# Gate spreading: eight-bank ring, separate gate ring, later PSUM evacuation and a new split of the one-hot work

A Trainium2 kernel in raw Bass, reviewed for correctness before it was run.

## The reference

~~~python
import math
import jax, jax.numpy as jnp
from jax import lax
import numpy as np
D_MODEL = 1024
BATCH = 1
SEQ = 512
DEPTH = 2
SB_HEADS = 8
SB_HEAD_DIM = 64
D_SB = SB_HEADS * SB_HEAD_DIM
MLA_HEADS = 8
MLA_NOPE_DIM = 64
MLA_ROPE_DIM = 32
MLA_QK_DIM = MLA_NOPE_DIM + MLA_ROPE_DIM
MLA_V_DIM = 64
MLA_Q_RANK = 256
MLA_KV_RANK = 128
D_MLA_OUT = MLA_HEADS * MLA_V_DIM
ROPE_THETA = 10000.0
D_MIX = D_SB + D_MLA_OUT
D_IN = 3 * D_SB + MLA_Q_RANK + MLA_KV_RANK + MLA_ROPE_DIM
Q_BLOCK = 128
PEER_HEADS = 8
PEER_N_KEYS = 128
PEER_N_EXPERTS = PEER_N_KEYS * PEER_N_KEYS
PEER_KEY_DIM = 256
PEER_HALF = PEER_KEY_DIM // 2
PEER_TOPK = 16
TOKEN_CHUNK = 128
DEEPNORM_ALPHA = (2.0 * DEPTH) ** 0.25
DEEPNORM_BETA = (8.0 * DEPTH) ** -0.25
LN_EPS = 1e-5
RMS_EPS = 1e-6
kernel_name = "hymba_sb_mla_peer_deepnorm"
def layer_norm(x, g, b):
    xf = x.astype(jnp.float32)
    mu = jnp.mean(xf, axis=-1, keepdims=True)
    var = jnp.mean(jnp.square(xf - mu), axis=-1, keepdims=True)
    return ((xf - mu) * lax.rsqrt(var + LN_EPS) * g + b).astype(x.dtype)
def rms_norm(x, g):
    xf = x.astype(jnp.float32)
    return (xf * lax.rsqrt(jnp.mean(jnp.square(xf), axis=-1, keepdims=True) + RMS_EPS) * g).astype(x.dtype)
def apply_rope(x, cos, sin):
    half = x.shape[-1] // 2
    x1, x2 = x[..., :half], x[..., half:]
    return jnp.concatenate([x1 * cos - x2 * sin, x2 * cos + x1 * sin], axis=-1).astype(x.dtype)
def stick_breaking_attention(q, k, v):
    S, d = q.shape[2], q.shape[3]
    scale = 1.0 / math.sqrt(d)
    outs = []
    for i in range(S // Q_BLOCK):
        q0, end = i * Q_BLOCK, (i + 1) * Q_BLOCK
        z = jnp.einsum('bhqd,bhkd->bhqk', q[:, :, q0:end], k[:, :, :end]).astype(jnp.float32) * scale
        t_idx = q0 + jnp.arange(Q_BLOCK)[:, None]
        s_idx = jnp.arange(end)[None, :]
        causal = s_idx < t_idx
        log_1m = jnp.where(causal, jax.nn.log_sigmoid(-z), 0.0)
        tail = lax.cumsum(log_1m, axis=3, reverse=True) - log_1m
        w = jnp.where(causal, jnp.exp(jax.nn.log_sigmoid(z) + tail), 0.0)
        outs.append(jnp.einsum('bhqk,bhkd->bhqd', w.astype(v.dtype), v[:, :, :end]))
    return jnp.concatenate(outs, axis=2)
def causal_softmax_attention(q, k, v):
    S, d = q.shape[2], q.shape[3]
    scale = 1.0 / math.sqrt(d)
    outs = []
    for i in range(S // Q_BLOCK):
        q0, end = i * Q_BLOCK, (i + 1) * Q_BLOCK
        s = jnp.einsum('bhqd,bhkd->bhqk', q[:, :, q0:end], k[:, :, :end]).astype(jnp.float32) * scale
        causal = jnp.arange(end)[None, :] <= (q0 + jnp.arange(Q_BLOCK)[:, None])
        p = jax.nn.softmax(jnp.where(causal, s, -jnp.inf), axis=-1)
        outs.append(jnp.einsum('bhqk,bhkd->bhqd', p.astype(v.dtype), v[:, :, :end]))
    return jnp.concatenate(outs, axis=2)
def hybrid_mixer(x, w_in, g_cq, w_uq, g_ckv, w_ukv, w_o, cos, sin):
    B, S, _ = x.shape
    h = x @ w_in
    cuts = [D_SB, 2 * D_SB, 3 * D_SB, 3 * D_SB + MLA_Q_RANK, 3 * D_SB + MLA_Q_RANK + MLA_KV_RANK]
    sb_q, sb_k, sb_v, c_q, c_kv, k_r = jnp.split(h, cuts, axis=-1)
    def heads(t, n):
        return t.reshape(B, S, n, -1).transpose(0, 2, 1, 3)
    o_sb = stick_breaking_attention(heads(sb_q, SB_HEADS), heads(sb_k, SB_HEADS), heads(sb_v, SB_HEADS))
    o_sb = o_sb.transpose(0, 2, 1, 3).reshape(B, S, D_SB)
    q = (rms_norm(c_q, g_cq) @ w_uq).reshape(B, S, MLA_HEADS, MLA_QK_DIM)
    q_nope, q_rope = q[..., :MLA_NOPE_DIM], q[..., MLA_NOPE_DIM:]
    q_rope = apply_rope(q_rope, cos[:, None, :], sin[:, None, :])
    k_rope = apply_rope(k_r, cos, sin)
    kv = (rms_norm(c_kv, g_ckv) @ w_ukv).reshape(B, S, MLA_HEADS, MLA_NOPE_DIM + MLA_V_DIM)
    k_nope, v_mla = kv[..., :MLA_NOPE_DIM], kv[..., MLA_NOPE_DIM:]
    q_full = jnp.concatenate([q_nope, q_rope], axis=-1)
    k_full = jnp.concatenate([k_nope, jnp.broadcast_to(k_rope[:, :, None, :], (B, S, MLA_HEADS, MLA_ROPE_DIM))], axis=-1)
    o_mla = causal_softmax_attention(q_full.transpose(0, 2, 1, 3), k_full.transpose(0, 2, 1, 3), v_mla.transpose(0, 2, 1, 3))
    o_mla = o_mla.transpose(0, 2, 1, 3).reshape(B, S, D_MLA_OUT)
    return jnp.concatenate([o_sb, o_mla], axis=-1) @ w_o
def peer_ffn(x, w_q, sub_keys, u_tab, v_tab):
    B, S, D = x.shape
    K = PEER_TOPK
    q = (x @ w_q).reshape(B, S, PEER_HEADS, 2, PEER_HALF)
    scores = jnp.einsum('bshcd,hcnd->bshcn', q, sub_keys).astype(jnp.float32)
    s_half, i_half = lax.top_k(scores, K)
    cand = (s_half[..., 0, :, None] + s_half[..., 1, None, :]).reshape(B, S, PEER_HEADS, K * K)
    s_top, c_idx = lax.top_k(cand, K)
    e_idx = (jnp.take_along_axis(i_half[..., 0, :], c_idx // K, axis=-1) * PEER_N_KEYS
             + jnp.take_along_axis(i_half[..., 1, :], c_idx % K, axis=-1))
    gate = jax.nn.softmax(s_top, axis=-1)
    n_chunks = (B * S) // TOKEN_CHUNK
    xs = x.reshape(n_chunks, TOKEN_CHUNK, D)
    idx = e_idx.reshape(n_chunks, TOKEN_CHUNK, PEER_HEADS * K)
    gs = gate.reshape(n_chunks, TOKEN_CHUNK, PEER_HEADS * K).astype(x.dtype)
    def chunk(args):
        xc, ic, gc = args
        u = jnp.take(u_tab, ic, axis=0)
        a = gc * jax.nn.gelu(jnp.einsum('td,tkd->tk', xc, u), approximate=False)
        v = jnp.take(v_tab, ic, axis=0)
        return jnp.einsum('tk,tkd->td', a, v)
    return lax.map(chunk, (xs, idx, gs)).reshape(B, S, D)
def setup_inputs(seed: int = 0) -> dict:
    key = jax.random.key(seed)
    ks = jax.random.split(key, 16)
    f32 = jnp.float32
    nrm = lambda k, shape: jax.random.normal(k, shape, f32)
    x = nrm(ks[0], (BATCH, SEQ, D_MODEL))
    col_scale = jnp.concatenate([jnp.ones((2 * D_SB,), f32), jnp.full((D_SB,), DEEPNORM_BETA, f32),
                                 jnp.ones((D_IN - 3 * D_SB,), f32)])
    w_in = nrm(ks[1], (DEPTH, D_MODEL, D_IN)) * D_MODEL ** -0.5 * col_scale
    g_cq = 1.0 + 0.02 * nrm(ks[2], (DEPTH, MLA_Q_RANK))
    w_uq = nrm(ks[3], (DEPTH, MLA_Q_RANK, MLA_HEADS * MLA_QK_DIM)) * MLA_Q_RANK ** -0.5
    g_ckv = 1.0 + 0.02 * nrm(ks[4], (DEPTH, MLA_KV_RANK))
    kv_scale = jnp.concatenate([jnp.ones((MLA_NOPE_DIM,), f32), jnp.full((MLA_V_DIM,), DEEPNORM_BETA, f32)])
    w_ukv = (nrm(ks[5], (DEPTH, MLA_KV_RANK, MLA_HEADS, MLA_NOPE_DIM + MLA_V_DIM)) * MLA_KV_RANK ** -0.5
             * kv_scale).reshape(DEPTH, MLA_KV_RANK, MLA_HEADS * (MLA_NOPE_DIM + MLA_V_DIM))
    w_o = nrm(ks[6], (DEPTH, D_MIX, D_MODEL)) * D_MIX ** -0.5 * DEEPNORM_BETA
    ln1_g = 1.0 + 0.02 * nrm(ks[7], (DEPTH, D_MODEL))
    ln1_b = 0.02 * nrm(ks[8], (DEPTH, D_MODEL))
    peer_wq = nrm(ks[9], (DEPTH, D_MODEL, PEER_HEADS * PEER_KEY_DIM)) * D_MODEL ** -0.5
    peer_keys = nrm(ks[10], (DEPTH, PEER_HEADS, 2, PEER_N_KEYS, PEER_HALF)) * PEER_HALF ** -0.5
    peer_u = nrm(ks[11], (DEPTH, PEER_N_EXPERTS, D_MODEL)) * D_MODEL ** -0.5
    peer_v = nrm(ks[12], (DEPTH, PEER_N_EXPERTS, D_MODEL)) * DEEPNORM_BETA
    ln2_g = 1.0 + 0.02 * nrm(ks[13], (DEPTH, D_MODEL))
    ln2_b = 0.02 * nrm(ks[14], (DEPTH, D_MODEL))
    return {"x": x, "w_in": w_in, "g_cq": g_cq, "w_uq": w_uq, "g_ckv": g_ckv, "w_ukv": w_ukv,
            "w_o": w_o, "ln1_g": ln1_g, "ln1_b": ln1_b, "peer_wq": peer_wq, "peer_keys": peer_keys,
            "peer_u": peer_u, "peer_v": peer_v, "ln2_g": ln2_g, "ln2_b": ln2_b}
def reference(x, w_in, g_cq, w_uq, g_ckv, w_ukv, w_o, ln1_g, ln1_b, peer_wq, peer_keys,
              peer_u, peer_v, ln2_g, ln2_b):
    S = x.shape[1]
    pos = jnp.arange(S, dtype=jnp.float32)
    inv_freq = ROPE_THETA ** (-jnp.arange(0, MLA_ROPE_DIM, 2, dtype=jnp.float32) / MLA_ROPE_DIM)
    ang = pos[:, None] * inv_freq[None, :]
    cos, sin = jnp.cos(ang), jnp.sin(ang)
    for l in range(DEPTH):
        mix = hybrid_mixer(x, w_in[l], g_cq[l], w_uq[l], g_ckv[l], w_ukv[l], w_o[l], cos, sin)
        x = layer_norm(DEEPNORM_ALPHA * x + mix, ln1_g[l], ln1_b[l])
        ffn = peer_ffn(x, peer_wq[l], peer_keys[l], peer_u[l], peer_v[l])
        x = layer_norm(DEEPNORM_ALPHA * x + ffn, ln2_g[l], ln2_b[l])
    return x
_drawn_inputs = setup_inputs
def setup_inputs(seed=0):
    import zlib
    import numpy as np
    out = dict(_drawn_inputs(seed))
    spreads = {}
    factors = {'g_cq': 7.889, 'g_ckv': 5.46}
    for name, (base, spread) in spreads.items():
        noise = np.random.default_rng([zlib.crc32(name.encode()), seed]).standard_normal(out[name].shape)
        drawn = base * np.exp(spread * noise) if base else spread * noise
        out[name] = __import__('jax').numpy.asarray(drawn.astype(out[name].dtype))
    for name, factor in factors.items():
        out[name] = (out[name] * factor).astype(out[name].dtype)
    return out
~~~

## The kernel before

This version passed the check below.

Parts that the change does not touch are left out, as marked.

~~~python
import math
from contextlib import ExitStack, contextmanager
import numpy as np
import concourse.bass as bass
from concourse import mybir
F32 = mybir.dt.float32
F32R = mybir.dt.float32r
U32 = mybir.dt.uint32
ALU = mybir.AluOpType
ACT = mybir.ActivationFunctionType
AX_X = mybir.AxisListType.X
P = 128
DEPTH = 2
S = 512
D = 1024
NT = S // P
ND = D // P
HALF = D // 2
HD = 64
PAIRS = 4
D_SB = 512
Q_RANK = 256
KV_RANK = 128
ROPE = 32
QK = HD + ROPE
LATENT0 = 3 * D_SB
LATENT = Q_RANK + KV_RANK
N_KEYS = 128
P_HEADS = 8
TOPK = 16
ALPHA = (2.0 * DEPTH) ** 0.25
LN_EPS = 1e-5
RMS_EPS = 1e-6
NEG = -3.0e38
PACK = {4: 0, 3: 512, 1: 896, 2: 1024}
PACKED = 1280
SB_AT = {s: PACK[NT - s] for s in range(NT)}
LA_AT = {t: PACK[t + 1] for t in range(NT)}
class Chain:
# ... lines 40 to 46 left out
    def link_plain(self, instruction):
        self.link(instruction)
        self.eng.sem_inc(self.passed, 1)
    def turn(self, i, per):
        self.base, self.n, self.per = i * per + self.credit, 0, per
    def turned(self, count):
# ... lines 53 to 55 left out
def phase(nc, names):
    with ExitStack() as ctx:
        sems = [ctx.enter_context(nc.semaphore(n)) for n in names]
# ... lines 59 to 63 left out
CREDIT = 1
# ... lines 65 to 71 left out
def make_constants(nc, c, rope_cos, rope_sin):
    with phase(nc, ["filled", "selected", "tables_in"]) as (block, filled, selected, tables_in):
        @block.gpsimd
        def _(pool):
# ... lines 76 to 80 left out
            nc.gpsimd.iota(c.count_top[:], [[1, TOPK]], base=0, channel_multiplier=0,
                           allow_small_or_imprecise_dtypes=True)
            nc.gpsimd.memset(c.ones[:], 1.0)
            pool.wait_ge(filled, 3)
# ... lines 85 to 135 left out
def latents(nc, c, m, l, w_in, g_cq, g_ckv):
    with ExitStack() as ctx:
        w = ctx.enter_context(nc.sbuf_tensor("w_lat", [P, ND, LATENT + ROPE], F32))
        w_swap = ctx.enter_context(nc.sbuf_tensor("w_lat_swap", [P, ND, ROPE], F32))
        g = ctx.enter_context(nc.sbuf_tensor("g_lat", [P, 3], F32))
        squares = ctx.enter_context(nc.sbuf_tensor("lat_squares", [P, NT, Q_RANK], F32))
        stat = ctx.enter_context(nc.sbuf_tensor("lat_stat", [P, 2, 2 * NT], F32))
        normed = ctx.enter_context(nc.sbuf_tensor("lat_normed", [P, NT, LATENT], F32))
        rot = ctx.enter_context(nc.sbuf_tensor("lat_rot", [P, S], F32))
        names = ["w_in_", "projected", "roped", "squared", "rooted", "dve_chain", "norm_done", "turned"]
        with phase(nc, names) as (block, loaded, projected, roped, squared, rooted, chain, norm_done, turned):
# ... lines 147 to 149 left out
            def _(sp):
# ... lines 151 to 153 left out
                sp.dma_start(g[:, 0:2], g_cq[bass.ds(l, 1)].rearrange("o (c p) -> p (o c)", p=P),
                             allow_slow_non_contiguous=True).then_inc(loaded, 16)
                sp.dma_start(g[:, 2:3], g_ckv[bass.ds(l, 1)].rearrange("o (c p) -> p (o c)", p=P),
                             allow_slow_non_contiguous=True).then_inc(loaded, 16)
            @block.tensor
            def _(pe):
# ... lines 160 to 212 left out
def stick_breaking(nc, c, m, l, w_in):
    with ExitStack() as ctx:
        def sb(name, shape):
            return ctx.enter_context(nc.sbuf_tensor(name, shape, F32))
# ... lines 217 to 221 left out
        wts = sb("sb_wts", [P, 2, PACKED])
        names = ["w_here", "projected", "evacuated", "scored", "sized", "logged", "soft_done", "masked",
                 "summed", "weighed", "ready", "mixed", "stored", "act_chain", "passed"]
        with phase(nc, names) as (block, w_here, projected, evacuated, scored, sized, logged, soft_done,
                                  masked, summed, weighed, ready, mixed, stored, act_chain, passed):
            z = [c.flat[:, 1536 * e:1536 * e + PACKED] for e in range(2)]
            @block.sync
            def _(sp):
                with sp.Fori(0, PAIRS) as p:
                    sp.wait_ge(projected, p * 3 + CREDIT)
                    for n in range(3):
# ... lines 233 to 235 left out
            def _(pe):
                with pe.Fori(0, PAIRS) as p:
                    pe.wait_ge(w_here, p * 48 + 48)
                    for n in range(2):
# ... lines 240 to 244 left out
                        mm.then_inc(projected, 1)
                    pe.wait_ge(evacuated, p * 3 + 1)
                    for t in range(NT):
                        for k in range(ND):
# ... lines 249 to 251 left out
                    mm.then_inc(projected, 1)
                    pe.wait_ge(evacuated, p * 3 + 2)
                    for e in range(2):
                        for s in (0, 1, 3, 2):
                            mm = nc.tensor.matmul(cols(z[e], SB_AT[s], S - s * P),
                                                  k_[HD * e:HD * (e + 1), s * P:(s + 1) * P],
                                                  q[HD * e:HD * (e + 1), s * P:], start=s != 3, stop=False,
                                                  skip_group_check=True)
                        mm.then_inc(scored, 1)
                    for e in range(2):
                        pe.wait_ge(masked, p * 2 + e + 1)
                        for j in range(NT):
                            for s in range(j + 1):
                                out = cols(z[e], SB_AT[s] + (j - s) * P, S - j * P)
                                mm = nc.tensor.matmul(out, (c.neg_tri if s == j else c.neg_ones)[:],
                                                      cols(soft[:, e], SB_AT[j], S - j * P),
                                                      start=False, stop=s == j, skip_group_check=True)
                        mm.then_inc(summed, 1)
                    pe.wait_ge(evacuated, p * 3 + 3)
                    for e in range(2):
                        pe.wait_ge(ready, p * 2 + e + 1)
                        for s in range(NT):
                            mm = nc.tensor.matmul(c.psum[HD * e:HD * (e + 1), 7, s * P:],
                                                  v[:, s, HD * e:HD * (e + 1)],
                                                  cols(wts[:, e], SB_AT[s], S - s * P),
                                                  start=s == 0, stop=s == NT - 1, skip_group_check=True)
                    mm.then_inc(mixed, 1)
            @block.scalar
            def _(act):
                with act.Fori(0, PAIRS) as p:
                    act.wait_ge(projected, p * 3 + 1 + CREDIT)
                    nc.scalar.mul(q[:], c.psum[:, 6, :], HD ** -0.5).then_inc(evacuated, 1)
                    act.wait_ge(projected, p * 3 + 2 + CREDIT)
                    nc.scalar.copy(k_[:], c.psum[:, 7, :]).then_inc(evacuated, 1)
                    act.wait_ge(projected, p * 3 + 3 + CREDIT)
                    nc.scalar.copy(v[:].rearrange("p t n -> p (t n)"), c.psum[:, 6, :]).then_inc(evacuated, 1)
                    for e in range(2):
                        act.wait_ge(scored, p * 2 + e + 1)
# ... lines 290 to 301 left out
            def _(dve):
                with dve.Fori(0, PAIRS) as p:
                    for e in range(2):
                        dve.wait_ge(logged, p * 2 + e + 1)
# ... lines 306 to 308 left out
            def _(pool):
                for sem in (projected, stored):
                    pool.sem_inc(sem, CREDIT)
                with pool.Fori(0, PAIRS) as p:
                    for sem, done, tile in ((soft_done, masked, soft), (weighed, ready, wts)):
                        for e in range(2):
# ... lines 315 to 321 left out
def latent_attention(nc, c, m, l, w_uq, w_ukv):
    with ExitStack() as ctx:
        def sb(name, shape):
            return ctx.enter_context(nc.sbuf_tensor(name, shape, F32))
# ... lines 326 to 340 left out
        with phase(nc, names) as (block, w_here, q_made, k_made, v_made, q_out, k_out, v_out, scored, biased,
# ... lines 342 to 345 left out
            def _(sp):
                with sp.Fori(0, PAIRS) as p:
                    sp.wait_ge(v_made, p + CREDIT)
                    uq = w_uq[bass.ds(l, 1), :, bass.ds(p * 2 * QK, 2 * QK)].rearrange(
# ... lines 350 to 358 left out
            def _(pe):
                with pe.Fori(0, PAIRS) as p:
                    pe.wait_ge(w_here, p * 112 + 112)
                    pe.wait_ge(stored, p + CREDIT)
                    pe.wait_ge(turned_out, p * 2 + CREDIT)
                    for e in range(2):
# ... lines 365 to 371 left out
                        mm = nc.tensor.matmul(c.psum[0:HD, 3 * e, :], wkv[:, e, 0, :], m.lat_t[:, 2, :],
                                              start=True, stop=True)
                        mm.then_inc(k_made, 1)
                        pe.wait_ge(q_out, p * 4 + 2 * e + 2)
                    for t in range(NT):
                        mm = nc.tensor.matmul(c.psum[:, 6, t * P:(t + 1) * P], m.lat_t[:, 2, t * P:(t + 1) * P],
                                              wkv[:, :, 1, :], start=True, stop=True)
                    mm.then_inc(v_made, 1)
                    for e in range(2):
                        pe.wait_ge(k_out, p * 2 + e + 1)
                        for t in (3, 2, 0, 1):
                            mm = nc.tensor.matmul(cols(sc[e], LA_AT[t], (t + 1) * P),
                                                  q[0:QK, e, t * P:(t + 1) * P], m.k_full[0:QK, e, 0:(t + 1) * P],
                                                  start=True, stop=True)
                        mm.then_inc(scored, 1)
                    for e in range(2):
# ... lines 388 to 394 left out
                    for e in range(2):
                        pe.wait_ge(turned_out, p * 2 + e + 1 + CREDIT)
                        for s in range(NT):
                            mm = nc.tensor.matmul(c.psum[HD * e:HD * (e + 1), 7, s * P:],
                                                  v[:, s, HD * e:HD * (e + 1)],
                                                  cols(probs_t[:, e], SB_AT[s], S - s * P),
                                                  start=s == 0, stop=s == NT - 1, skip_group_check=True)
                    mm.then_inc(mixed, 1)
            @block.scalar
            def _(act):
                with act.Fori(0, PAIRS) as p:
                    for e in range(2):
                        act.wait_ge(q_made, p * 2 + e + 1)
# ... lines 408 to 427 left out
            def _(dve):
                ch = Chain(dve, chain)
                with dve.Fori(0, PAIRS) as p:
                    ch.turn(p, 8)
                    for e in range(2):
                        dve.wait_ge(q_made, p * 2 + e + 1)
# ... lines 434 to 470 left out
class Norm:
    def __init__(self, nc, ctx, name):
        def sb(part, shape):
            return ctx.enter_context(nc.sbuf_tensor(f"{name}_{part}", shape, F32))
# ... lines 475 to 477 left out
def project_out(nc, c, m, l, w_o, ln_g, ln_b):
    with ExitStack() as ctx:
        w = ctx.enter_context(nc.sbuf_tensor("w_out", [P, ND, D], F32))
# ... lines 481 to 536 left out
def route(nc, c, r, l, w_q, keys):
    with ExitStack() as ctx:
        def sb(name, shape, dt=F32):
            return ctx.enter_context(nc.sbuf_tensor(name, shape, dt))
# ... lines 541 to 543 left out
        q = sb("rt_q", [P, 2, S])
        score = sb("rt_score", [P, NT, 2, N_KEYS])
        score2 = sb("rt_score2", [P, NT, 2, N_KEYS])
        best = sb("rt_best", [P, NT, 2, TOPK])
        best_at = sb("rt_best_at", [P, NT, 2, TOPK], U32)
# ... lines 549 to 558 left out
        PER = 11
        with phase(nc, names) as (block, w_here0, w_here1, key_here, keys_turned, q_made, keys_out, q_out, scored,
# ... lines 561 to 563 left out
            def _(sp):
                with sp.Fori(0, P_HEADS) as h:
                    sp.wait_ge(keys_turned, h + CREDIT)
                    sp.dma_start(key[:], keys[bass.ds(l, 1), bass.ds(h, 1)]
# ... lines 568 to 573 left out
            def _(pool):
                nc.gpsimd.memset(hit[:], 0.0).then_inc(looked_up, 2)
                for sem, n in ((keys_turned, CREDIT), (q_made, 2), (keys_out, CREDIT), (score_out, CREDIT),
                               (chain, PER)):
                    pool.sem_inc(sem, n)
                with pool.Fori(0, P_HEADS) as h:
                    for half in range(2):
                        pool.wait_ge(hit_made, h * 2 + half + 1)
# ... lines 582 to 586 left out
            def _(pe):
                with pe.Fori(0, P_HEADS) as h:
                    pe.wait_ge(key_here, h * 16 + 16)
                    pe.wait_ge(keys_out, h + CREDIT)
# ... lines 591 to 602 left out
                    for t in range(NT):
                        for half in range(2):
                            mm = nc.tensor.matmul(c.flat[:, 2048 + (2 * t + half) * P:2048 + (2 * t + half + 1) * P],
                                                  q[:, half, t * P:(t + 1) * P], key_t[:, half, :],
                                                  start=True, stop=True)
                    mm.then_inc(scored, 1)
            @block.scalar
            def _(act):
                with act.Fori(0, P_HEADS) as h:
                    act.wait_ge(keys_turned, h + 1 + CREDIT)
                    nc.scalar.copy(key_t[:].rearrange("p c k -> p (c k)"), c.psum[:, 0, 0:2 * P]).then_inc(keys_out, 1)
# ... lines 614 to 618 left out
                    nc.scalar.copy(score[:].rearrange("p t c n -> p (t c n)"),
                                   c.flat[:, 2048:2048 + NT * 2 * N_KEYS]).then_inc(score_out, 1)
            @block.vector
            def _(dve):
                ch = Chain(dve, chain, PER, passed)
                def top16(pairs):
# ... lines 625 to 637 left out
                    ch.link_plain(ins)
                with dve.Fori(0, P_HEADS) as h:
                    ch.turn(h, PER)
                    dve.wait_ge(score_out, h + 1 + CREDIT)
                    dve.sem_inc(passed, 1)
# ... lines 643 to 662 left out
                            hit[:, half].rearrange("p t k a -> p (t k) a"),
                            part_f[:, half].rearrange("p t k -> p (t k)").unsqueeze(2).broadcast_to(
                                [P, NT * TOPK, TOPK]),
                            c.count_top[:].unsqueeze(1).broadcast_to([P, NT * TOPK, TOPK]),
                            ALU.is_equal).then_inc(hit_made, 1)
                ch.turned(P_HEADS)
                for half in range(2):
                    dve.wait_ge(looked_up, P_HEADS * 2 + half + 1)
                    nc.vector.tensor_reduce(r.index[:, half, :, P_HEADS, :], hit[:, half], AX_X, ALU.add)
def gates(nc, c, r):
    with ExitStack() as ctx:
        def sb(name, shape):
            return ctx.enter_context(nc.sbuf_tensor(name, shape, F32))
        e = sb("gt_exp", [P, NT, P_HEADS, TOPK])
        total = sb("gt_total", [P, NT * P_HEADS])
        share = sb("gt_share", [P, NT * P_HEADS])
        with phase(nc, ["dve_chain", "exped", "turned", "evacuated"]) as (block, chain, exped, turned, evacuated):
            ef = e[:].rearrange("p t h k -> p (t h) k")
            shape = [P, NT * P_HEADS, TOPK]
            @block.vector
            def _(dve):
                ch = Chain(dve, chain)
                top = r.top[:].rearrange("p t h k -> p (t h) k")
                ch.link(nc.vector.tensor_tensor(ef, top, top[:, :, 0:1].broadcast_to(shape), ALU.subtract))
                dve.wait_ge(exped, 1)
                ch.link(nc.vector.tensor_reduce(total[:], ef, AX_X, ALU.add))
                ch.link(nc.vector.reciprocal(share[:], total[:]))
                ch.link(nc.vector.tensor_tensor(ef, ef, share[:].unsqueeze(2).broadcast_to(shape), ALU.mult))
            @block.scalar
            def _(act):
                act.wait_ge(chain, 1)
                nc.scalar.activation(e[:], e[:], ACT.Exp).then_inc(exped, 1)
                for n in range(3):
                    act.wait_ge(turned, n + 1)
                    nc.scalar.copy(r.turned[:, n, :], c.psum[:, n, :]).then_inc(evacuated, 1)
            @block.tensor
            def _(pe):
                for n, tile in enumerate((r.index[:, 0, :, 1:], r.index[:, 1, :, 1:], e)):
                    if n == 2:
                        pe.wait_ge(chain, 4)
                    for t in range(NT):
                        mm = nc.tensor.transpose(c.psum[:, n, t * P:(t + 1) * P],
                                                 tile[:, t].rearrange("p h k -> p (h k)"), c.ident[:])
                    mm.then_inc(turned, 1)
def spread_gates(nc, c, r, gate_dram):
    RING = 4
    GROUPS = P // 4
    BODY = 8
    TURNS = NT * GROUPS // BODY
    ONE_HOT_BY = "PADAPADD"
    with ExitStack() as ctx:
        hot_j = ctx.enter_context(nc.sbuf_tensor("sg_hot_j", [P, RING, 4, N_KEYS], F32))
        gate_i = ctx.enter_context(nc.sbuf_tensor("sg_gate_i", [P, RING, 4, N_KEYS], F32))
        apart = ctx.enter_context(nc.sbuf_tensor("sg_apart", [P, 4, N_KEYS], F32))
        pool_j = ctx.enter_context(nc.sbuf_tensor("sg_pool_j", [P, BODY, 4], F32))
        out = [ctx.enter_context(nc.sbuf_tensor(f"sg_out{b}", [P, N_KEYS, P], F32)) for b in range(2)]
        by = {e: ONE_HOT_BY.count(e) for e in "PAD"}
        names = ["made", "hot_pool", "hot_act", "hot_dve", "staged", "apart_done", "passed", "multiplied", "evacuated",
                 "written0", "written1"]
        with phase(nc, names) as (block, made, hot_pool, hot_act, hot_dve, staged, apart_done, passed, multiplied,
                                  evacuated, *written):
            hot = {"P": hot_pool, "A": hot_act, "D": hot_dve}
            def nth(g):
                return ONE_HOT_BY[:g + 1].count(ONE_HOT_BY[g])
            @block.gpsimd
            def _(pool):
                pool.sem_inc(multiplied, RING)
                pool.sem_inc(evacuated, RING)
                pool.sem_inc(hot_pool, by["P"])
                with pool.Fori(0, TURNS) as i:
                    for g in range(BODY):
                        if ONE_HOT_BY[g] != "P":
                            continue
                        pool.wait_ge(staged, i * by["P"] + nth(g))
                        pool.wait_ge(multiplied, i * BODY + (g + 1))
                        pool.sem_inc(passed, 1)
                        for n in range(4):
                            ins = nc.gpsimd.tensor_scalar(hot_j[:, g % RING, n, :], c.count_keys[:],
                                                          pool_j[:, g, n:n + 1], None, ALU.is_equal)
                        ins.then_inc(hot_pool, 1)
            @block.vector
            def _(dve):
                with dve.Fori(0, TURNS) as i:
                    for g in range(BODY):
                        at4 = bass.ds(i * (4 * BODY) + 4 * g, 4)
                        if ONE_HOT_BY[g] == "P":
                            dve.wait_ge(hot_pool, i * by["P"] + nth(g))
                            nc.vector.tensor_copy(pool_j[:, g, :], r.turned[:, 1, at4]).then_inc(staged, 1)
                        dve.wait_ge(multiplied, i * BODY + (g + 1))
                        for n in range(4):
                            at = bass.ds(i * (4 * BODY) + (4 * g + n), 1)
                            ins = nc.vector.tensor_scalar(gate_i[:, g % RING, n, :], c.count_keys[:],
                                                          r.turned[:, 0, at], r.turned[:, 2, at],
                                                          ALU.is_equal, ALU.mult)
                        ins.then_inc(made, 1)
                        if ONE_HOT_BY[g] == "D":
                            nc.vector.tensor_tensor(
                                hot_j[:, g % RING], c.count_keys[:].unsqueeze(1).broadcast_to([P, 4, N_KEYS]),
                                r.turned[:, 1, at4].unsqueeze(2).broadcast_to([P, 4, N_KEYS]),
                                ALU.is_equal).then_inc(hot_dve, 1)
            @block.tensor
            def _(pe):
                with pe.Fori(0, TURNS) as i:
                    for g in range(BODY):
                        e = ONE_HOT_BY[g]
                        pe.wait_ge(made, i * BODY + (g + 1))
                        pe.wait_ge(hot[e], i * by[e] + (nth(g) + (by[e] if e == "P" else 0)))
                        pe.wait_ge(evacuated, i * BODY + (g + 1))
                        for n in range(4):
                            mm = nc.tensor.matmul(c.psum[:, g % RING, n * P:(n + 1) * P], hot_j[:, g % RING, n, :],
                                                  gate_i[:, g % RING, n, :], start=True, stop=True)
                        mm.then_inc(multiplied, 1)
            @block.scalar
            def _(act):
                def one_hot(i, t, g):
                    act.wait_ge(multiplied, i * BODY + (t * GROUPS + g + 1))
                    for n in range(4):
                        at = bass.ds(i * (4 * BODY) + (t * P + 4 * g + n), 1)
                        ins = nc.scalar.activation(apart[:, n, :], c.count_keys[:], ACT.Abs,
                                                   bias=r.turned[:, 1, at], scale=-1.0)
                    ins.then_inc(apart_done, 1)
                    act.wait_ge(apart_done, i * by["A"] + (t * by["A"] * GROUPS // BODY + nth(g)))
                    nc.scalar.activation(hot_j[:, g % RING], apart[:], ACT.Relu, bias=c.ones[:, 0:1],
                                         scale=-1.0).then_inc(hot_act, 1)
                for t in range(NT):
                    if t >= 2:
                        act.wait_ge(written[t % 2], 64 * (t // 2))
                    with act.Fori(0, GROUPS // BODY) as i:
                        for g in range(BODY):
                            if ONE_HOT_BY[g] == "A":
                                one_hot(i, t, g)
                            if g == 0:
                                continue
                            evacuate(nc, c, act, out[t % 2], i, t, g - 1, multiplied, evacuated, GROUPS, BODY, RING)
                        evacuate(nc, c, act, out[t % 2], i, t, BODY - 1, multiplied, evacuated, GROUPS, BODY, RING)
            @block.sync
            def _(sp):
                for t in range(NT):
                    sp.wait_ge(evacuated, (t + 1) * GROUPS + RING)
                    for q in range(4):
                        n = N_KEYS // 4
                        sp.dma_start(gate_dram[q * n:(q + 1) * n, :, t * P:(t + 1) * P].rearrange("i j t -> j i t"),
                                     out[t % 2][:, q * n:(q + 1) * n, :]).then_inc(written[t % 2], 16)
                for sem in written:
                    sp.wait_ge(sem, 64 * NT // 2)
def evacuate(nc, c, act, out, i, t, g, multiplied, evacuated, groups, body, ring):
    act.wait_ge(multiplied, i * body + (t * groups + g + 1 + ring))
    nc.scalar.copy(out[:, :, bass.ds(i * (4 * body) + 4 * g, 4)],
                   c.psum[:, g % ring, :].rearrange("p (n i) -> p i n", n=4)).then_inc(evacuated, 1)
def experts(nc, c, l, x_hi, x_lo, ffn, peer_u, peer_v, gate_dram):
    GB = 2
    BODY = 2 * GB
    TURNS = N_KEYS // BODY
    with ExitStack() as ctx:
        def sb(name, shape, dt=F32):
            return ctx.enter_context(nc.sbuf_tensor(name, shape, dt))
        u = sb("ex_u", [P, BODY, D])
        v = sb("ex_v", [P, BODY, D])
        gate = sb("ex_gate", [P, BODY, S])
        ut_hi, ut_lo = (sb(f"ex_ut_{n}", [P, 2, D], F32R) for n in ("hi", "lo"))
        v_hi, v_lo = (sb(f"ex_v_{n}", [P, 2, GB, D], F32R) for n in ("hi", "lo"))
        a_hi, a_lo = (sb(f"ex_a_{n}", [P, 2, GB, S], F32R) for n in ("hi", "lo"))
        act_out = sb("ex_act", [P, 2, S])
        a_full = sb("ex_a", [P, 2, S])
        names = ([f"u_here{s}" for s in range(BODY)] + [f"v_here{s}" for s in range(BODY)]
                 + [f"gate_here{s}" for s in range(BODY)]
                 + ["u_turned", "u_high", "u_low", "hidden", "gelued", "gated", "a_high", "a_low", "v_high", "v_low",
                    "summed", "added", "zeroed"])
        with phase(nc, names) as (block, *sems):
            u_here, v_here, gate_here = sems[0:BODY], sems[BODY:2 * BODY], sems[2 * BODY:3 * BODY]
            (u_turned, u_high, u_low, hidden, gelued, gated, a_high, a_low, v_high, v_low,
             summed, added, zeroed) = sems[3 * BODY:]
            @block.sync
            def _(sp):
                def load(i, s, first):
                    at = bass.ds(i * (BODY * P) + s * P, P) if not first else slice(s * P, (s + 1) * P)
                    key = bass.ds(i * BODY + s, 1) if not first else slice(s, s + 1)
                    if not first:
                        sp.wait_ge(u_turned, i * (2 * BODY) + (2 * (s + 1) - 2 * BODY))
                    sp.dma_start(u[:, s, :], peer_u[bass.ds(l, 1), at].rearrange("o p d -> (o p) d")
                                 ).then_inc(u_here[s], 16)
                    if not first:
                        sp.wait_ge(gated, i * BODY + (s + 1 - BODY))
                        sp.wait_ge(a_low, i * BODY + (s + 1 - BODY))
                    sp.dma_start(gate[:, s, :], gate_dram[key].rearrange("o j t -> (o j) t")
                                 ).then_inc(gate_here[s], 16)
                    if not first:
                        sp.wait_ge(v_low, i * BODY + (s + 1 - BODY))
                    sp.dma_start(v[:, s, :], peer_v[bass.ds(l, 1), at].rearrange("o p d -> (o p) d")
                                 ).then_inc(v_here[s], 16)
                for s in range(BODY):
                    load(0, s, True)
                with sp.Fori(1, TURNS) as i:
                    for s in range(BODY):
                        load(i, s, False)
            @block.tensor
            def _(pe):
                def turn_u(i, s):
                    pe.wait_ge(u_here[s], i * 16 + 16)
                    for h in range(2):
                        if not (isinstance(i, int) and s == 0):
                            pe.wait_ge(u_low, i * (2 * BODY) + (2 * s + h - 1))
                        for k in range(4):
# ... lines 866 to 868 left out
                def hide(i, s):
                    pe.wait_ge(u_low, i * (2 * BODY) + (2 * s + 2))
                    if not (isinstance(i, int) and s < 2):
                        pe.wait_ge(gelued, i * BODY + (s - 1))
                    for k in range(ND):
# ... lines 874 to 878 left out
                def add_up(i, par, part):
# ... lines 880 to 882 left out
                    for t in (2 * part, 2 * part + 1):
                        tok = slice(t * P, (t + 1) * P)
                        for h in range(2):
                            n = 2 * t + h
                            if not (isinstance(i, int) and par == 0 and n < 4):
                                pe.wait_ge(added, i * 16 + (8 * par + n - 3))
                            half = slice(h * HALF, (h + 1) * HALF)
# ... lines 890 to 894 left out
                            mm.then_inc(summed, 1)
                def turn(i, first):
                    for s, (di, par, part) in enumerate(((-1, 0, 1), (-1, 1, 0), (-1, 1, 1), (0, 0, 0))):
                        turn_u(i, s)
                        if not first or di == 0:
                            add_up(i + di, par, part)
                        hide(i, s)
                turn(0, True)
                with pe.Fori(1, TURNS) as i:
                    turn(i, False)
                add_up(TURNS - 1, 0, 1)
                add_up(TURNS - 1, 1, 0)
                add_up(TURNS - 1, 1, 1)
            def free_group(eng, i, s, first):
                if not first:
                    eng.wait_ge(summed, i * 16 + (8 * (s // GB) - 8))
            @block.scalar
            def _(act):
                def turn(i, first):
                    for s in range(BODY):
                        for h in range(2):
# ... lines 916 to 918 left out
                        act.wait_ge(v_here[s], i * 16 + 16)
                        free_group(act, i, s, first)
                        nc.scalar.copy(v_hi[:, s // GB, s % GB, :], v[:, s, :]).then_inc(v_high, 1)
                        act.wait_ge(hidden, i * BODY + (s + 1))
                        if not (first and s < 2):
                            act.wait_ge(gated, i * BODY + (s - 1))
                            act.wait_ge(a_high, i * BODY + (s - 1))
                        nc.scalar.activation(act_out[:, s % 2, :], c.psum[:, 2 + s % 2, :],
                                             ACT.Gelu).then_inc(gelued, 1)
                turn(0, True)
                with act.Fori(1, TURNS) as i:
                    turn(i, False)
            @block.gpsimd
            def _(pool):
                nc.gpsimd.memset(ffn[:], 0.0).then_inc(zeroed, 1)
                def turn(i, first):
                    for s in range(BODY):
                        pool.wait_ge(gate_here[s], i * 16 + 16)
                        pool.wait_ge(gelued, i * BODY + (s + 1))
                        if not (first and s < 2):
                            pool.wait_ge(a_low, i * BODY + (s - 1))
                        nc.gpsimd.tensor_tensor(a_full[:, s % 2, :], act_out[:, s % 2, :], gate[:, s, :],
                                                ALU.mult).then_inc(gated, 1)
                turn(0, True)
                with pool.Fori(1, TURNS) as i:
                    turn(i, False)
            @block.vector
            def _(dve):
                def add(i, first_sum):
                    for n in range(first_sum, first_sum + 4):
                        dve.wait_ge(summed, i * 16 + (n + 1))
                        at = ffn[:, (n % 8) // 2, (n % 2) * HALF:(n % 2 + 1) * HALF]
                        nc.vector.tensor_tensor(at, at, c.psum[:, 4 + n % 4, :], ALU.add).then_inc(added, 1)
                def turn(i, first):
                    for s in range(BODY):
                        for h in range(2):
                            dve.wait_ge(u_high, i * (2 * BODY) + (2 * s + h + 1))
                            at = slice(h * HALF, (h + 1) * HALF)
                            nc.vector.tensor_tensor(ut_lo[:, s % 2, at], c.psum[:, h, :],
                                                    ut_hi[:, s % 2, at].bitcast(F32), ALU.subtract).then_inc(u_low, 1)
                        if not first or s == 3:
                            add(i, 4 * s - 12)
                        dve.wait_ge(v_high, i * BODY + (s + 1))
# ... lines 962 to 973 left out
                dve.wait_ge(zeroed, 1)
                turn(0, True)
                with dve.Fori(1, TURNS) as i:
                    turn(i, False)
                for first_sum in (4, 8, 12):
                    add(TURNS - 1, first_sum)
class Tiles:
    pass
def build(nc, x, w_in, g_cq, w_uq, g_ckv, w_ukv, w_o, ln1_g, ln1_b, peer_wq, peer_keys, peer_u, peer_v,
          ln2_g, ln2_b, rope_cos, rope_sin, out, gate_dram):
    with ExitStack() as whole:
        def tile(ctx, name, shape, dt=F32):
            return ctx.enter_context(nc.sbuf_tensor(name, shape, dt))
# ... lines 987 to 992 left out
        c.neg_mask = tile(whole, "neg_mask", [P, P])
        c.count_keys = tile(whole, "count_keys", [P, N_KEYS])
        c.count_top = tile(whole, "count_top", [P, TOPK])
        c.ones = tile(whole, "ones", [P, 1])
        c.cos = tile(whole, "cos", [P, S])
        c.sin = tile(whole, "sin", [P, S])
        c.psum = whole.enter_context(nc.psum_tensor("banks", [P, 8, 512], F32))
        c.flat = c.psum[:].rearrange("p b n -> p (b n)")
        make_constants(nc, c, rope_cos, rope_sin)
        load_x(nc, c, x)
        with nc.Fori(0, DEPTH) as l:
            transpose_x(nc, c)
            with ExitStack() as ctx:
# ... lines 1006 to 1030 left out
_INS = ["x", "w_in", "g_cq", "w_uq", "g_ckv", "w_ukv", "w_o", "ln1_g", "ln1_b", "peer_wq", "peer_keys",
# ... lines 1032 to 1037 left out
def kernel(**inputs):
    import concourse.bacc as bacc
    from concourse.bass_utils import run_bass_kernel_spmd
    nc = bacc.Bacc("TRN2", target_bir_lowering=False, num_devices=1)
    arrays, args = {}, []
    for name in _INS:
        arrays[f"in_{name}_dram"] = np.ascontiguousarray(inputs[name])
    arrays["rope_cos_dram"], arrays["rope_sin_dram"] = rope_tables()
    for name, a in arrays.items():
        args.append(nc.dram_tensor(name, a.shape, mybir.dt.from_np(a.dtype), kind="ExternalInput").ap())
    args.append(nc.dram_tensor("out_0_dram", (1, S, D), F32, kind="ExternalOutput").ap())
    args.append(nc.dram_tensor("gates_dram", (N_KEYS, N_KEYS, S), F32).ap())
# ... lines 1050 to 1052 left out
~~~

## The change

The change deepens the pipeline of `spread_gates`. The PSUM and one-hot ring grows from four to eight slots, while the gate operand keeps a ring of four to limit SBUF. ScalarE now builds its one-hot tiles up to three groups ahead of the group it evacuates, so it waits less on TensorE. One more one-hot per turn moves to GpSimd and one fewer stays on VectorE.

~~~diff
--- before.py
+++ after.py
@@ -704,16 +704,19 @@
                         mm = nc.tensor.transpose(c.psum[:, n, t * P:(t + 1) * P],
                                                  tile[:, t].rearrange("p h k -> p (h k)"), c.ident[:])
                     mm.then_inc(turned, 1)
 def spread_gates(nc, c, r, gate_dram):
-    RING = 4
+    RING = 8
+    GATE_RING = 4
     GROUPS = P // 4
     BODY = 8
-    TURNS = NT * GROUPS // BODY
-    ONE_HOT_BY = "PADAPADD"
+    TILE_TURNS = GROUPS // BODY
+    TURNS = NT * TILE_TURNS
+    LAG = 3
+    ONE_HOT_BY = "PADPAPAD"
     with ExitStack() as ctx:
         hot_j = ctx.enter_context(nc.sbuf_tensor("sg_hot_j", [P, RING, 4, N_KEYS], F32))
-        gate_i = ctx.enter_context(nc.sbuf_tensor("sg_gate_i", [P, RING, 4, N_KEYS], F32))
+        gate_i = ctx.enter_context(nc.sbuf_tensor("sg_gate_i", [P, GATE_RING, 4, N_KEYS], F32))
         apart = ctx.enter_context(nc.sbuf_tensor("sg_apart", [P, 4, N_KEYS], F32))
         pool_j = ctx.enter_context(nc.sbuf_tensor("sg_pool_j", [P, BODY, 4], F32))
         out = [ctx.enter_context(nc.sbuf_tensor(f"sg_out{b}", [P, N_KEYS, P], F32)) for b in range(2)]
         by = {e: ONE_HOT_BY.count(e) for e in "PAD"}
@@ -747,12 +750,12 @@
                         at4 = bass.ds(i * (4 * BODY) + 4 * g, 4)
                         if ONE_HOT_BY[g] == "P":
                             dve.wait_ge(hot_pool, i * by["P"] + nth(g))
                             nc.vector.tensor_copy(pool_j[:, g, :], r.turned[:, 1, at4]).then_inc(staged, 1)
-                        dve.wait_ge(multiplied, i * BODY + (g + 1))
+                        dve.wait_ge(multiplied, i * BODY + (g + 1 + RING - GATE_RING))
                         for n in range(4):
                             at = bass.ds(i * (4 * BODY) + (4 * g + n), 1)
-                            ins = nc.vector.tensor_scalar(gate_i[:, g % RING, n, :], c.count_keys[:],
+                            ins = nc.vector.tensor_scalar(gate_i[:, g % GATE_RING, n, :], c.count_keys[:],
                                                           r.turned[:, 0, at], r.turned[:, 2, at],
                                                           ALU.is_equal, ALU.mult)
                         ins.then_inc(made, 1)
                         if ONE_HOT_BY[g] == "D":
@@ -769,9 +772,9 @@
                         pe.wait_ge(hot[e], i * by[e] + (nth(g) + (by[e] if e == "P" else 0)))
                         pe.wait_ge(evacuated, i * BODY + (g + 1))
                         for n in range(4):
                             mm = nc.tensor.matmul(c.psum[:, g % RING, n * P:(n + 1) * P], hot_j[:, g % RING, n, :],
-                                                  gate_i[:, g % RING, n, :], start=True, stop=True)
+                                                  gate_i[:, g % GATE_RING, n, :], start=True, stop=True)
                         mm.then_inc(multiplied, 1)
             @block.scalar
             def _(act):
                 def one_hot(i, t, g):
@@ -780,22 +783,27 @@
                         at = bass.ds(i * (4 * BODY) + (t * P + 4 * g + n), 1)
                         ins = nc.scalar.activation(apart[:, n, :], c.count_keys[:], ACT.Abs,
                                                    bias=r.turned[:, 1, at], scale=-1.0)
                     ins.then_inc(apart_done, 1)
-                    act.wait_ge(apart_done, i * by["A"] + (t * by["A"] * GROUPS // BODY + nth(g)))
+                    act.wait_ge(apart_done, i * by["A"] + (t * by["A"] * TILE_TURNS + nth(g)))
                     nc.scalar.activation(hot_j[:, g % RING], apart[:], ACT.Relu, bias=c.ones[:, 0:1],
                                          scale=-1.0).then_inc(hot_act, 1)
+                def empty(i, t, g):
+                    evacuate(nc, c, act, out[t % 2], i, t, g, multiplied, evacuated, GROUPS, BODY, RING)
+                def turn(i, t, first):
+                    for g in range(BODY):
+                        if ONE_HOT_BY[g] == "A":
+                            one_hot(i, t, g)
+                        if g >= LAG or not first:
+                            empty(i, t, g - LAG)
                 for t in range(NT):
                     if t >= 2:
                         act.wait_ge(written[t % 2], 64 * (t // 2))
-                    with act.Fori(0, GROUPS // BODY) as i:
-                        for g in range(BODY):
-                            if ONE_HOT_BY[g] == "A":
-                                one_hot(i, t, g)
-                            if g == 0:
-                                continue
-                            evacuate(nc, c, act, out[t % 2], i, t, g - 1, multiplied, evacuated, GROUPS, BODY, RING)
-                        evacuate(nc, c, act, out[t % 2], i, t, BODY - 1, multiplied, evacuated, GROUPS, BODY, RING)
+                    turn(0, t, True)
+                    with act.Fori(1, TILE_TURNS) as i:
+                        turn(i, t, False)
+                    for g in range(BODY - LAG, BODY):
+                        empty(TILE_TURNS - 1, t, g)
             @block.sync
             def _(sp):
                 for t in range(NT):
                     sp.wait_ge(evacuated, (t + 1) * GROUPS + RING)
~~~

## The check

The check is the build for the chip, then a run in the instruction-level simulator with its race detector on. The run must end, and the outputs must be finite and agree with the reference within bounds. The ways it can end:

A. it passes
B. a data race: two accesses to the same memory (SBUF, PSUM or DRAM) that nothing orders, a PSUM bank conflict among them
C. a semaphore race: a wait that different increments can meet, or an increment or clear that is not ordered with a wait and can change what the wait sees
D. deadlock or hang: instructions wait on each other for ever, whether the build finds the cycle, the simulator stops, or the run times out
E. NaN or inf turns up in an output or on the way
F. wrong values: finite, but they differ from the reference by more than the check allows
G. a read of memory that was never written or still holds another tile's data, or an access out of bounds
H. the build refuses the kernel: no space, an operand or instruction that the hardware rules do not allow, or a check of the builder such as low-precision accumulation
I. the chip stops the program with an error

## The review, before the run

Notation: G is the global group number, 0 to 127. `RING = 8`, `GATE_RING = 4`, `LAG = 3`. "PADPAPAD" gives P at 0, 3, 5, A at 1, 4, 6 and D at 2, 7.

**PSUM banks.** PE writes bank G%8 after `pe.wait_ge(evacuated, i * BODY + (g + 1))`. With a credit of 8, that means group G-8 has been copied out. ACT reads after `multiplied` reaches G+1+8, so group G is finished. All eight banks belong to this phase. Four `start=True` matmuls fill disjoint columns of one bank and none accumulates. Safe.

**hot_j.** Slot g always has the same writer, because RING equals BODY. Pool and ACT wait for `multiplied` at G+1, so group G-8 is done. The VectorE one-hot follows the stricter gate wait. Safe.

**gate_i.** The slot was last read by group G-4, so G-3 real increments are needed. With the credit that is G+5, and `g + 1 + RING - GATE_RING` is g+5. Writer and matmul both index `g % GATE_RING`. Safe.

**pool_j.** VectorE waits on `hot_pool` with credit 3, which frees the slot used eight groups earlier. Three stagings and three Pool results per turn match `by["P"]`. PE adds the same credit. Safe.

**ACT order and counts.**
- The first turn empties groups 0 to 4.
- Trips i = 1 to 3 empty 8i-3 to 8i+4, that is 5 to 28.
- The tail empties 29 to 31, for 32 per tile. SP's `(t + 1) * GROUPS + RING` matches.
- For g = -3 and i = 1, the output column is 32-12 = 20, which is group 5. `-3 % 8` is bank 5, and the wait is for 8-3+1+8 = 14, or six real products. All correct.
- `apart_done` counts 12 per tile and 3 per turn, matching `t * by["A"] * TILE_TURNS`.

**Deadlock.** Before emptying G-3, ACT has built every one-hot up to G and emptied up to G-4. PE at G-3 needs only G-11 emptied. VectorE at G-3 needs product G-7. The tile tail needs products 29 to 31; the last A group is 30 and is already built. No cycle.

**Credits.** PE cannot raise `multiplied`, nor ACT `evacuated`, before Pool's credit has been seen. No wait can be met by the wrong increment.

**out.** A tile reuses a buffer only after `written` reaches 64, which is four DMAs. The previous tile's late evacuations are issued before that wait. Safe.

**SBUF.** `hot_j` grows from 8 to 16 KiB. This phase takes 16384 + 8192 + 2048 + 128 + 131072 = 157824 bytes per partition. With x, its transpose, the constants and the routing tiles estimated at about 52 KB, the total is near 210 KB. The Trainium skill's SBUF page leaves about 208 KiB, or 212992 bytes. It is tight but appears to fit, and a gate ring of eight would not have fitted.

**Builder.** The peeled turn passes an int through `bass.ds`, which should reduce to a static slice. The negative addend starts at a positive column, because the loop begins at 1.

**Least trusted place: `apart`.** It is a single buffer. Abs writes it and Relu reads it, with `apart_done` ordering that read after the write. The next one-hot's Abs overwrites it.

Before, evacuations up to g-2 preceded each one-hot. The previous A product, and therefore its Relu, was known complete through PE. Now only groups up to g-4 have been emptied:
- one-hot 4 follows evacuation 0, while the previous A is 1;
- one-hot 6 follows evacuation 2, while the previous A is 4;
- one-hot 9 follows evacuation 5, while the previous A is 6.

No semaphore now orders Relu's read before the next Abs write. What remains is ScalarE's program order. The skill's PSUM page calls that queue strict FIFO, and its VectorE page describes the same-engine danger as a read after a write. A later streaming write behind an earlier read should hold. The old Abs writes are already complete through `apart_done`, so write-after-write is closed. A detector that demands completion for every same-engine conflict would report B here.

Numerics are unchanged: the one-hots are exact.

Chances: A 62, B 23, C 2, D 2, E 1, F 2, G 1, H 6, I 1.

Forecast: A

## The result

The version failed with a data race.

~~~text
RaceCondition: Single-core race (core 0)
WRITE(sg_apart) without proper synchronization with prior op READ(sg_apart) which is Activation instruction #182, but this WRITE is only synchronized with Activation instructions through #181.
Prior Instruction I-2391 : ACT Activation wait:S[apart_done]>=1 out=[dt.float32@sg_hot_j_set+512:[[4096, 128], [1, 512]]] in=[dt.float32@sg_apart_set:[[512, 128], [1, 512]], dt.float32@ones_set:[[1, 128], [1, 1]], -1, 0] func=ActivationFunctionType.Relu  update:S[hot_act]++1
Current Instruction I-2395 : ACT Activation wait:S[multiplied]>=5 out=[dt.float32@sg_apart_set:[[512, 128], [1, 128]]] in=[dt.float32@count_keys_set:[[128, 128], [1, 128]], dt.float32@picks_t_set+528:[[1536, 128], [1, 1]], -1, 0] func=ActivationFunctionType.Abs 
~~~

## The repair

A later version passed the same check. Against the failing version:

~~~diff
--- before.py
+++ after.py
@@ -726,18 +726,19 @@
                                   evacuated, *written):
             hot = {"P": hot_pool, "A": hot_act, "D": hot_dve}
             def nth(g):
                 return ONE_HOT_BY[:g + 1].count(ONE_HOT_BY[g])
             @block.gpsimd
             def _(pool):
                 pool.sem_inc(multiplied, RING)
                 pool.sem_inc(evacuated, RING)
                 pool.sem_inc(hot_pool, by["P"])
+                pool.sem_inc(hot_act, by["A"])
                 with pool.Fori(0, TURNS) as i:
                     for g in range(BODY):
                         if ONE_HOT_BY[g] != "P":
                             continue
                         pool.wait_ge(staged, i * by["P"] + nth(g))
                         pool.wait_ge(multiplied, i * BODY + (g + 1))
                         pool.sem_inc(passed, 1)
                         for n in range(4):
                             ins = nc.gpsimd.tensor_scalar(hot_j[:, g % RING, n, :], c.count_keys[:],
@@ -763,34 +764,36 @@
                                 hot_j[:, g % RING], c.count_keys[:].unsqueeze(1).broadcast_to([P, 4, N_KEYS]),
                                 r.turned[:, 1, at4].unsqueeze(2).broadcast_to([P, 4, N_KEYS]),
                                 ALU.is_equal).then_inc(hot_dve, 1)
             @block.tensor
             def _(pe):
                 with pe.Fori(0, TURNS) as i:
                     for g in range(BODY):
                         e = ONE_HOT_BY[g]
                         pe.wait_ge(made, i * BODY + (g + 1))
-                        pe.wait_ge(hot[e], i * by[e] + (nth(g) + (by[e] if e == "P" else 0)))
+                        pe.wait_ge(hot[e], i * by[e] + (nth(g) + (0 if e == "D" else by[e])))
                         pe.wait_ge(evacuated, i * BODY + (g + 1))
                         for n in range(4):
                             mm = nc.tensor.matmul(c.psum[:, g % RING, n * P:(n + 1) * P], hot_j[:, g % RING, n, :],
                                                   gate_i[:, g % GATE_RING, n, :], start=True, stop=True)
                         mm.then_inc(multiplied, 1)
             @block.scalar
             def _(act):
                 def one_hot(i, t, g):
+                    done = t * by["A"] * TILE_TURNS + nth(g)
                     act.wait_ge(multiplied, i * BODY + (t * GROUPS + g + 1))
+                    act.wait_ge(hot_act, i * by["A"] + (done - 1 + by["A"]))
                     for n in range(4):
                         at = bass.ds(i * (4 * BODY) + (t * P + 4 * g + n), 1)
                         ins = nc.scalar.activation(apart[:, n, :], c.count_keys[:], ACT.Abs,
                                                    bias=r.turned[:, 1, at], scale=-1.0)
                     ins.then_inc(apart_done, 1)
-                    act.wait_ge(apart_done, i * by["A"] + (t * by["A"] * TILE_TURNS + nth(g)))
+                    act.wait_ge(apart_done, i * by["A"] + done)
                     nc.scalar.activation(hot_j[:, g % RING], apart[:], ACT.Relu, bias=c.ones[:, 0:1],
                                          scale=-1.0).then_inc(hot_act, 1)
                 def empty(i, t, g):
                     evacuate(nc, c, act, out[t % 2], i, t, g, multiplied, evacuated, GROUPS, BODY, RING)
                 def turn(i, t, first):
                     for g in range(BODY):
                         if ONE_HOT_BY[g] == "A":
                             one_hot(i, t, g)
                         if g >= LAG or not first:
~~~

## Which parts matter

Each of these was run through the same check:

- only the part of the repair at lines 735 to 735 (from `with pool.Fori(0, TURNS) as i:`) of the failing version: failed with a data race ("RaceCondition: Single-core race (core 0) / READ(sg_hot_j) without proper synchronization with prior op WRITE(sg_hot_j) which is Activation instruction #182, but this READ is only synchronized with Activation instructions through #177. / Prior Instruction I-2392 : ACT Activation wait:S[apart_done]>=1 out=[dt.float32@sg_hot_j_set+512:[[4096, 128], [1, 512]]] in=[dt.float32@sg_apart_set:[[512, 128], [1, 512]], dt.float32@ones_set:[[1, 128], [1, 1]], -1, 0] func=ActivationFunctionType.Relu  update:S[hot_act]++1")
- only the part of the repair at lines 772 to 772 (from `pe.wait_ge(hot[e], i * by[e] + (nth(g) + (by[e] if e == "P" else 0)))`) of the failing version: failed with a data race, as before
- only the part of the repair at lines 781 to 782 (from `act.wait_ge(multiplied, i * BODY + (t * GROUPS + g + 1))`) of the failing version: deadlocked ("DeadlockException: Deadlock detected! / simulate(): machine quiescent with 11 timeline(s) still parked — deadlock: /   core 0 I-2308: parked on SemWait { wait: SyncWait { sync_type: semaphore, id: 172, ant_name: Some("hot_act"), wait_mode: sem_ge_reg, wait_value: None, wait_reg: Some("PE_tmp_2305") }, receive_overhead_ns: 12 }")
- the repair without its part at lines 735 to 735 (from `with pool.Fori(0, TURNS) as i:`) of the failing version: deadlocked ("DeadlockException: Deadlock detected! / simulate(): machine quiescent with 11 timeline(s) still parked — deadlock: /   core 0 I-2306: parked on SemWait { wait: SyncWait { sync_type: semaphore, id: 172, ant_name: Some("hot_act"), wait_mode: sem_ge_reg, wait_value: None, wait_reg: Some("PE_tmp_2294") }, receive_overhead_ns: 12 }")
- the repair without its part at lines 772 to 772 (from `pe.wait_ge(hot[e], i * by[e] + (nth(g) + (by[e] if e == "P" else 0)))`) of the failing version: failed with a data race ("RaceCondition: Single-core race (core 0) / READ(sg_hot_j) without proper synchronization with prior op WRITE(sg_hot_j) which is Activation instruction #182, but this READ is only synchronized with Activation instructions through #177. / Prior Instruction I-2393 : ACT Activation wait:S[apart_done]>=1 out=[dt.float32@sg_hot_j_set+512:[[4096, 128], [1, 512]]] in=[dt.float32@sg_apart_set:[[512, 128], [1, 512]], dt.float32@ones_set:[[1, 128], [1, 1]], -1, 0] func=ActivationFunctionType.Relu  update:S[hot_act]++1")
- the repair without its part at lines 787 to 787 (from `act.wait_ge(apart_done, i * by["A"] + (t * by["A"] * TILE_TURNS + nth(`) of the failing version: passed the check

## Why

**The fault.** `apart` is a single buffer. In `one_hot`, four Abs activations fill it and one Relu reads it into `hot_j`. The line `act.wait_ge(apart_done, ...)` orders the Relu after the Abs writes. No wait in `one_hot` orders the next Abs writes after that Relu's read.

Before the change, a round trip through TensorE supplied that order. The Relu raises `hot_act`, the matmul of that group waits for it and raises `multiplied`, and ScalarE's evacuation of that group waits for `multiplied`. With A groups at 1, 3 and 5 and evacuation one group behind, one-hot 3 came after evacuation 1. One-hot 5 came after evacuation 3, and group 9 after evacuation 7. The earlier Relu was always known to be complete.

`LAG = 3` breaks this chain. With the A groups of `"PADPAPAD"`, which one group behind would still have been covered:

- One-hot 4 follows only `empty` of group 0, while the previous A group is 1.
- One-hot 6 follows `empty` of group 2, while the previous A group is 4.
- One-hot 9 follows `empty` of group 5, while the previous A group is 6.

The wait inside `one_hot` does not help. For group 4 it is `multiplied` >= 5, which the credit of 8 already meets. The evacuation of group 0 waits for 9, so it proves one product, that of group 0, whose one-hot GpSimd made.

**The message.** The prior instruction is the Relu with `wait:S[apart_done]>=1` and output `sg_hot_j_set+512`. A slot is 512 elements, so this is slot 1, group 1. The current instruction is an Abs with `wait:S[multiplied]>=5`, so g + 1 = 5. Its bias offset is 528 = 512 + 16, which is row 1, column 16, the first Abs of group 4. The Abs is synchronized through #181, which fits the last Abs of group 1 seen through `apart_done`. The Relu, #182, is not covered.

**The repair.** The added `act.wait_ge(hot_act, i * by["A"] + (done - 1 + by["A"]))` makes one-hot k wait for the credit of 3 plus k-1 finished Relus. This orders the previous read before the new write. It is a real cure, not a way to silence the check.

Three edits are needed together as written, and the part runs show it:

- The new wait alone deadlocks. ScalarE's first `one_hot` waits for `hot_act` >= 3 ahead of its first Relu, and without the credit only ScalarE's own Relus, all behind that wait, raise `hot_act`. TensorE's group 1, later in the data flow, then waits on `hot_act` too. The message shows a wait on `hot_act` whose register is `PE_tmp_2305`.
- The repair without `pool.sem_inc(hot_act, by["A"])` deadlocks for the same reason.
- The credit alone, or the repair without the TensorE line, races on `sg_hot_j`. The wait `hot_act` >= 1 for group 1 is met by the credit, so the matmul can read before the Relu has written.
- The TensorE threshold alone fails as before, because it does not touch `apart`.

The edit of the `apart_done` wait only reuses `done`. The repair passed without it, so it has nothing to do with the fault.

**Not settled.** A smaller form would wait for `done - 1` with no credit and leave the TensorE line alone. By arithmetic it gives the same order, with a first threshold of 0 (not run). Two `apart` slots would let one-hot 6 reuse the slot of group 1 after `empty` of group 2, and one-hot 9 that of group 4 after `empty` of group 5. By arithmetic the evacuations would then prove the older Relus complete (not run).

## On a chip

Nothing shown establishes harm on a chip. The Trainium skill's PSUM page calls ScalarE's queue strict FIFO, and, between two instructions of one engine, the stale data that its VectorE page reports is for a read after a write. The code also places at least one evacuation copy between each Relu and the next Abs, so harm looks unlikely, but no shown source guarantees this write-after-read order and no chip run was made.

## The review in hindsight

The review found the cause and chose the wrong letter. It named `apart` as the least trusted place, listed the pairs 1 and 4, 4 and 6, 6 and 9, and wrote "No semaphore now orders Relu's read before the next Abs write." That is the reported race.

The step that went wrong is "What remains is ScalarE's program order", followed by "A later streaming write behind an earlier read should hold." It assumed that the detector accepts queue order on one engine for a write after a read. The check is a race detector, so the question was whether a wait proves completion, not whether the hardware would probably behave. The review stated this itself in "would report B here", yet gave B 23 and A 62.

The arithmetic that should have weighed more was at hand. The wait before one-hot 4 is `multiplied` >= 5 against a credit of 8, so it proves nothing. The old schedule proved the Relu's completion at every reuse, and the new one had lost that proof.

The other closures (banks, `gate_i`, counts, SBUF) were not contradicted: the repaired version kept those lines and passed.

## What to carry to other kernels

When a change delays a consumer or adds ring depth, list every single-slot scratch buffer whose reuse was ordered only by that consumer's wait, and recount with real numbers which products are proven at each reuse. Count a wait's credit first: a threshold at or below a credit that a bare `sem_inc` gives up front proves none of the producer's work. In this run the race detector did not take ScalarE's program order as ordering a write after an earlier read. When credit is added to a semaphore, check every existing waiter and raise each threshold that is meant to count real increments, because the part runs here raced or deadlocked when one side was missing.
